# A change to a kernel

A Trainium2 kernel in Tile for eight cores. Each change is traced through the code before it is run; then its result is given, and at the end why.

## The inputs

From the reference program:

~~~python
D_MODEL = 1024
BATCH = 1
SEQ = 256
DEPTH = 1
DEC_BATCH = 1
DEC_SEQ = 512
PAST_LEN = 128
D_REC = 512
N_REC_HEADS = 8
REC_HEAD = D_REC // N_REC_HEADS
CONV_W = 4
CONV_LEFT = 2
LRU_C = 8.0
D_SGU = 512
N_SGU_HEADS = 8
SGU_HEAD = D_SGU // N_SGU_HEADS
CHUNK = 128
D_MIX = D_REC + D_SGU
D_IN = 2 * D_REC + 2 * D_SGU
N_GROUPS = 4
N_EXP_PER_GROUP = 4
N_EXPERTS = N_GROUPS * N_EXP_PER_GROUP
TOP_K = 2
D_EXPERT = 512
D_PLE = 256
EPS = 1e-6
kernel_name = "hymba_style_rglru_sgu_hiermoe_encoder"
~~~

The reference program's inputs, by name, type and shape, before any split over the cores:

~~~text
x_prompt: bfloat16 [1, 256, 1024]
x_sample: bfloat16 [1, 512, 1024]
p_prompt: bfloat16 [1, 1, 256, 256]
p_sample: bfloat16 [1, 1, 512, 256]
g_mix: bfloat16 [1, 1024]
w_in: bfloat16 [1, 1024, 2048]
conv_w: bfloat16 [1, 4, 512]
conv_b: bfloat16 [1, 512]
lru_w_a: bfloat16 [1, 2, 8, 64, 64]
lru_b_a: bfloat16 [1, 2, 512]
lru_w_x: bfloat16 [1, 2, 8, 64, 64]
lru_b_x: bfloat16 [1, 2, 512]
lru_lambda: bfloat16 [1, 2, 512]
sgu_ln_g: bfloat16 [1, 512]
sgu_ln_b: bfloat16 [1, 512]
sgu_w_s: bfloat16 [1, 8, 128, 128]
sgu_b_s: bfloat16 [1, 8, 128]
g_rec_out: bfloat16 [1, 512]
g_sgu_out: bfloat16 [1, 512]
w_out: bfloat16 [1, 1024, 1024]
g_ffn: bfloat16 [1, 1024]
w_router_group: bfloat16 [1, 1024, 4]
b_router_group: bfloat16 [1, 4]
w_router_expert: bfloat16 [1, 1024, 16]
b_router_expert: bfloat16 [1, 16]
w_exp_gate: bfloat16 [1, 16, 1024, 512]
w_exp_up: bfloat16 [1, 16, 1024, 512]
w_exp_down: bfloat16 [1, 16, 512, 1024]
g_ple: bfloat16 [1, 1024]
w_ple_gate: bfloat16 [1, 1024, 1024]
w_ple_proj: bfloat16 [1, 256, 1024]
g_final: bfloat16 [1024]
~~~

## The kernel

This version passes the check below.

~~~python
import concourse.bass as bass
import concourse.tile as tile
from concourse import mybir
from concourse.masks import make_identity
F32 = mybir.dt.float32
BF = mybir.dt.bfloat16
ALU = mybir.AluOpType
AF = mybir.ActivationFunctionType
AX = mybir.AxisListType
GROUPS = [list(range(8))]
EPS = 1e-6
W = 28
HW = W // 2
NS = 8 * W
def input_shard_spec():
    c8 = ("core_a", "core_b", "hbm")
    return {
        "p_prompt": (None, None, c8, None),
        "p_sample": (None, None, c8, None),
        "conv_w": (None, None, c8),
        "conv_b": (None, c8),
        "lru_w_a": (None, None, c8, None, None),
        "lru_b_a": (None, None, c8),
        "lru_w_x": (None, None, c8, None, None),
        "lru_b_x": (None, None, c8),
        "lru_lambda": (None, None, c8),
        "sgu_ln_g": (None, c8),
        "sgu_ln_b": (None, c8),
        "sgu_w_s": (None, c8, None, None),
        "sgu_b_s": (None, c8, None),
    }
def kernel(tc, ins, outs):
    nc = tc.nc
    from contextlib import ExitStack
    with ExitStack() as st:
        body(nc, tc, ins, outs, st)
def body(nc, tc, ins, outs, st):
    sb = st.enter_context(tc.sbuf_pool(name="sb", bufs=1))
    pp = st.enter_context(tc.psum_pool(name="ps", bufs=8))
    sgs = st.enter_context(tc.sbuf_pool(name="sgs", bufs=3))
    def ps(shape, dt=F32):
        return pp.tile(shape, dt, name="bank")
    shared = {"x_sb": "A", "fin_all": "A", "xT": "B", "z0": "B", "z1": "c1b", "zz1": "c1b", "zz2": "c2", "h": "c2",
              "tr": "c3", "hT": "c3", "ti": "c4", "y0": "c4", "av": "c5", "h2": "c5", "bv": "c6", "th": "c6",
              "dg": "c7", "vh": "c4b", "y1": "c7", "xs0": "c8", "xs1": "c6", "hg": "c9", "xr1": "c4b", "win": "c8", "junkV": "c9", "a2": "c10", "t": "c10"}
    def T(name, shape, dt=F32):
        return sb.tile(shape, dt, name=name, tag=shared.get(name, name))
    def dep(later, earlier):
        tc.add_manual_dep(later.ins, earlier.ins.name,
                          mybir.DependencyInfo(mybir.DependencyClass.Sync, mybir.DependencyReason.DATA))
    man = tc.manual_schedule()
    man.__enter__()
    x_sb = T("x_sb", [128, 6, 1024], BF)
    xs_v = ins["x_sample"][0].rearrange("(i p) d -> p i d", p=128)
    nc.sync.dma_start(x_sb[:, 0:2, :], ins["x_prompt"][0].rearrange("(i p) d -> p i d", p=128))
    nc.sync.dma_start(x_sb[:, 2:4, :], xs_v[:, 0:2, :])
    gmix = T("gmix", [128, 8], BF)
    nc.sync.dma_start(gmix[:], ins["g_mix"][0].rearrange("(k p) -> p k", p=128), allow_slow_non_contiguous=True)
    pid = nc.partition_id()
    win = T("win", [128, 8, 4, 64], BF)
    win_v = ins["w_in"][0].rearrange("(k p) n -> p k n", p=128)
    for slot, q in enumerate((0, 2, 1, 3)):
        nc.scalar.dma_start(win[:, :, slot], win_v[:, :, bass.ds(pid * 64 + q * 512, 64)])
    small = T("small", [128, 3], BF)
    ident = T("ident", [128, 128], BF)
    make_identity(nc, ident[:])
    cw = T("cw", [64, 4], BF)
    cb = T("cb", [128, 2], BF)
    cbv = ins["conv_b"][0].rearrange("(c o) -> c o", o=1)
    wa = T("wa", [128, 64], BF)
    wx = T("wx", [128, 64], BF)
    ws = T("ws", [128, 128], BF)
    lnb = T("lnb", [128, 64], BF)
    bs = T("bs", [1, 128], BF)
    nc.gpsimd.dma_start(small[:, 2:3], ins["lru_lambda"][0].rearrange("d (c o) -> (d c) o", o=1))
    nc.gpsimd.dma_start(ws[:], ins["sgu_w_s"][0, 0])
    nc.gpsimd.dma_start(lnb[:], ins["sgu_ln_b"][0:1, :].to_broadcast([128, 64]))
    nc.gpsimd.dma_start(bs[:], ins["sgu_b_s"][0])
    nc.gpsimd.dma_start(wa[:], ins["lru_w_a"][0, :, 0].rearrange("d i j -> (d i) j"))
    nc.gpsimd.dma_start(wx[:], ins["lru_w_x"][0, :, 0].rearrange("d i j -> (d i) j"))
    nc.gpsimd.dma_start(x_sb[:, 4:6, :], xs_v[:, 2:4, :])
    ones = T("ones", [128, 512], BF)
    nc.vector.memset(ones[:], 1.0)
    onesf = T("onesf", [128, 128])
    nc.vector.memset(onesf[:], 1.0)
    mhalf = T("mhalf", [128, 8])
    nc.vector.memset(mhalf[:], -0.5)
    zz1 = T("zz1", [128, 776], BF)
    nc.vector.memset(zz1[:, 0:2], 0.0)
    nc.vector.memset(zz1[:, 258:260], 0.0)
    nc.vector.memset(zz1[:, 772:773], 0.0)
    bind = T("bind", [128, 2], BF)
    nc.vector.memset(bind[:], 0.0)
    nc.vector.memset(bind[0:64, 0:1], 1.0)
    nc.vector.memset(bind[64:128, 1:2], 1.0)
    spe = T("spe", [128, 4])
    nc.scalar.activation(spe[:, 3:4], mhalf[:, 0:1], AF.Ln, scale=-2.0)
    def warm(n, rhs):
        pw = ps([128, rhs.shape[-1]])
        for i in range(n):
            nc.tensor.matmul(pw[:], ones[0:rhs.shape[0], 0:128], rhs, start=True, stop=True)
    warm(9, ones[:])
    epst = T("epst", [128, 1])
    nc.vector.memset(epst[:], EPS)
    euler = T("euler", [128, 1])
    nc.vector.memset(euler[:], 2.718281828459045)
    wout = T("wout", [128, 8, 1024], BF)
    wo_v = ins["w_out"][0].rearrange("(s r c) n -> s c r n", s=2, c=64)
    gcat = T("gcat", [128, 8], BF)
    xown = T("xown", [96, 1024], BF)
    p_sb = T("p_sb", [96, 256], BF)
    gffn = T("gffn", [96, 1024], BF)
    gple = T("gple", [96, 1024], BF)
    gfin = T("gfin", [96, 1024], BF)
    wr = T("wr", [128, 8, 20], BF)
    br = T("br", [96, 20], BF)
    w1 = T("w1", [128, 2, 8, 512], BF)
    w3 = T("w3", [128, 2, 8, 512], BF)
    w2 = T("w2", [128, 2, 4, 1024], BF)
    wproj = T("wproj", [128, 2, 1024], BF)
    wple = T("wple", [128, 8, 1024], BF)
    def load_expert(dst, src, e, parts=2, after=None):
        v = ins[src][0, bass.ds(pid * 2 + e, 1)].rearrange("o (k p) n -> p (o k) n", p=128)
        n = v.shape[1] // parts
        for i in range(parts):
            d = nc.sync.dma_start(dst[:, e, i * n:i * n + n], v[:, i * n:i * n + n])
            if after is not None:
                dep(d, after)
    xT = T("xT", [128, 8, 768], BF)
    ssq = T("ssq", [128, 6])
    rs = T("rs", [128, 6])
    junkA = T("junkA", [128, 1024], BF)
    junkV = T("junkV", [128, 1024], BF)
    dg = T("dg", [128, 6, 128])
    zz2 = T("zz2", [128, 768])
    g2 = T("g2", [128, 768], BF)
    gsq = T("gsq", [128, 768], BF)
    u = T("u", [128, 768], BF)
    vt = T("vt", [128, 6, 64], BF)
    stt = T("stt", [128, 12])
    spm = T("spm", [128, 1])
    cwf = T("cwf", [64, 4])
    cbf = T("cbf", [128, 2])
    dcw = T("dcw", [64, 4, 2, 64], BF)
    halfi = T("halfi", [128, 2, 64], BF)
    hb = T("hb", [128, 2])
    spr = T("spr", [128, 1])
    wsT = T("wsT", [128, 128], BF)
    B2 = T("B2", [128, 128])
    off = (2, 260, 516)
    seqs = ((0, 256, 2), (256, 512, 260))
    xc = T("xc", [128, 768], BF)
    tr = T("tr", [128, 768])
    ti = T("ti", [128, 768])
    av = T("av", [128, 768])
    a2 = T("a2", [128, 768])
    bv = T("bv", [128, 768])
    hh_ = T("hh_", [128, 768], BF)
    yT = T("yT", [128, 8, 96], BF)
    ysl = (yT[:, :, 0:32], yT[:, :, 32:96])
    p1, p2, pS = {}, {}, {}
    def rev(t0, n):
        return slice(t0 + n - 1, t0 - 1 if t0 else None, -1)
    def own(ap, n):
        return ap.rearrange("c (s f) -> c s f", s=8)
    def transpose_x(j):
        for i in (2 * j, 2 * j + 1):
            pt = ps([128, 8, 128], BF)
            for k in range(8):
                nc.tensor.transpose(pt[:, k, :], x_sb[:, i, k * 128:(k + 1) * 128], ident[:])
            ev = nc.vector.tensor_copy(xT[:, :, i * 128:(i + 1) * 128], pt[:])
        return ev
    def sumsq(i, dve=False):
        if dve:
            nc.vector.tensor_tensor_reduce(junkV[:], x_sb[:, i, :], x_sb[:, i, :], 1.0, 0.0, ALU.mult, ALU.add, ssq[:, i:i + 1])
        else:
            nc.scalar.activation(junkA[:], x_sb[:, i, :], AF.Square, accum_out=ssq[:, i:i + 1])
    def scale_rows(j):
        js = slice(2 * j, 2 * j + 2)
        nc.vector.tensor_scalar(ssq[:, js], ssq[:, js], 1.0 / 1024, EPS, ALU.mult, ALU.add)
        nc.gpsimd.tensor_tensor(rs[:, js], ssq[:, js], mhalf[:, 0:2], ALU.pow)
    def scale_mm(j):
        S = ps([128, 256])
        for ii in range(2):
            i = 2 * j + ii
            nc.vector.tensor_scalar(dg[:, i, :], ident[:], rs[:, i:i + 1], None, ALU.mult)
            nc.tensor.matmul(S[:, ii * 128:(ii + 1) * 128], onesf[:], dg[:, i, :], start=True, stop=True)
        Ss = T("Ss%d" % (j % 2), [128, 256])
        nc.scalar.copy(Ss[:], S[:])
        pS[j] = Ss
    def z_mm(j, m):
        p = ps([128, 256])
        for k in range(8):
            nc.tensor.matmul(p[:], win[:, k, 2 * m:2 * m + 2, :].rearrange("p q c -> p (q c)"),
                             xT[:, k, j * 256:(j + 1) * 256], start=k == 0, stop=k == 7)
        (p1, p2)[m][j] = p
    def z_out(j, m):
        if m:
            cs = slice(j * 256, (j + 1) * 256)
            nc.vector.tensor_tensor(zz2[:, cs], p2[j][:], pS[j][:], ALU.mult)
            nc.scalar.activation(g2[:, cs], zz2[:, cs], AF.Gelu_apprx_tanh)
            nc.gpsimd.tensor_tensor(gsq[64:128, cs], g2[64:128, cs], g2[64:128, cs], ALU.mult)
        else:
            nc.vector.tensor_tensor(zz1[:, off[j]:off[j] + 256], p1[j][:], pS[j][:], ALU.mult)
    def gelu_u(j):
        nc.scalar.activation(u[64:128, j * 256:(j + 1) * 256], zz1[64:128, off[j]:off[j] + 256], AF.Gelu_apprx_tanh)
    def stats_mm(j):
        pst = pstat[0]
        js = slice(2 * j, 2 * j + 2)
        pv = ps([128, 2, 64], BF)
        for ii in range(2):
            ts = slice((2 * j + ii) * 128, (2 * j + ii + 1) * 128)
            nc.tensor.transpose(pv[:, ii, :], g2[64:128, ts], ident[64:128, 64:128])
            nc.tensor.matmul(pst[:, 2 * j + ii:2 * j + ii + 1], g2[64:128, ts], ones[64:128, 0:1], start=True, stop=True)
        for ii in range(2):
            i = 2 * j + ii
            nc.tensor.matmul(pst[:, 6 + i:7 + i], gsq[64:128, i * 128:(i + 1) * 128], ones[64:128, 0:1], start=True, stop=True)
        return pv
    def conv(q, c0, c1):
        t0, n, o = seqs[q]
        m = c1 - c0
        pc = ps([128, m])
        for k in range(4):
            nc.tensor.matmul(pc[:], dcw[:, k].rearrange("p a c -> p (a c)"), zz1[0:64, o - 2 + c0 + k:o - 2 + c0 + k + m],
                             start=k == 0, stop=k == 3)
        nc.scalar.activation(xc[0:64, t0 + c0:t0 + c1], pc[0:64, :], AF.Identity, bias=cbf[0:64, 0:1])
        last = t0 + n - 1 - c1
        nc.vector.tensor_scalar(xc[64:128, t0 + n - 1 - c0:last if last >= 0 else None:-1], pc[64:128, :], cbf[64:128, 0:1], None, ALU.add)
    def gates(q):
        t0, n, o = seqs[q]
        s = slice(t0, t0 + n)
        for (dst, w, b) in ((tr, wa, 0), (ti, wx, 1)):
            pr = ps([128, n])
            nc.tensor.matmul(pr[0:64, :], w[0:64, :], xc[0:64, s], start=True, stop=True)
            nc.tensor.matmul(pr[64:128, :], w[64:128, :], xc[64:128, s], start=True, stop=True)
            nc.scalar.activation(dst[:, s], pr[:], AF.Tanh, bias=hb[:, b:b + 1], scale=0.5)
        nc.vector.scalar_tensor_tensor(bv[:, s], ti[:, s], 1.0, xc[:, s], ALU.add, ALU.mult)
    def decay(q):
        t0, n, o = seqs[q]
        s = slice(t0, t0 + n)
        nc.scalar.activation(av[:, s], tr[:, s], AF.Exp, bias=spm[:], scale=spm[:])
        nc.vector.scalar_tensor_tensor(a2[:, s], av[:, s], 1.0, av[:, s], ALU.min, ALU.mult)
        nc.vector.tensor_scalar(a2[:, s], a2[:, s], 1.0, None, ALU.min)
    def root(q):
        t0, n, o = seqs[q]
        s = slice(t0, t0 + n)
        nc.scalar.activation(a2[:, s], a2[:, s], AF.Sqrt, bias=1.0, scale=-1.0)
    def scan(q):
        t0, n, o = seqs[q]
        s = slice(t0, t0 + n)
        nc.vector.tensor_tensor(bv[:, s], bv[:, s], a2[:, s], ALU.mult)
        nc.vector.tensor_tensor_scan(hh_[:, s], av[:, s], bv[:, s], 0.0, ALU.mult, ALU.add)
        ph = ps([64, n])
        nc.tensor.matmul(ph[:], halfi[:, 0, :], hh_[:, s], start=True, stop=False)
        nc.tensor.matmul(ph[:], halfi[:, 1, :], hh_[:, rev(t0, n)], start=False, stop=True)
        return ph
    def rec_out(q, ph):
        t0, n, o = seqs[q]
        nc.vector.tensor_tensor(ysl[q][0:64], own(ph[:], n), own(g2[0:64, t0:t0 + n], n), ALU.mult)
    def win_scale(slot, eng):
        eng.tensor_tensor(win[:, :, slot], win[:, :, slot], gmix[:].unsqueeze(2).to_broadcast([128, 8, 64]), ALU.mult)
    def sgu_mm(q):
        t0, n, o = seqs[q]
        pm = ps([128, n])
        for i in range(n // 128):
            nc.tensor.matmul(pm[64:128, i * 128:(i + 1) * 128], vh[:, t0 // 128 + i, :], wsT[:], start=True, stop=True)
        return pm
    def sgu_out(q, pm):
        t0, n, o = seqs[q]
        s = slice(t0, t0 + n)
        nc.vector.scalar_tensor_tensor(sgt[64:128, s].rearrange("c (i t) -> c i t", t=128),
                                       pm[64:128, :].rearrange("c (i t) -> c i t", t=128), cbf[64:128, 1:2],
                                       B2[64:128, :].unsqueeze(1).to_broadcast([64, n // 128, 128]), ALU.mult, ALU.add)
        nc.gpsimd.tensor_tensor(ysl[q][64:128], own(sgt[64:128, s], n), own(u[64:128, s], n), ALU.mult)
    sgt = T("sgt", [128, 768], BF)
    vh = T("vh", [128, 6, 64], BF)
    def recurrence_constants():
        nc.vector.tensor_copy(cwf[:], cw[:])
        nc.vector.tensor_copy(cbf[:, 0:1], cb[:, 0:1])
        nc.vector.tensor_copy(cbf[64:128, 1:2], cb[64:128, 1:2])
        for k in range(4):
            nc.vector.tensor_scalar(dcw[:, k], ident[0:64, 0:64].unsqueeze(1).to_broadcast([64, 2, 64]), cwf[:, k:k + 1], None, ALU.mult)
    def recurrence_constants2():
        nc.vector.tensor_scalar(halfi[:].rearrange("p a c -> p (a c)"), ident[:], 0.5, None, ALU.mult)
        nc.vector.tensor_scalar(hb[:], small[:, 0:2], 0.5, None, ALU.mult)
        nc.vector.tensor_scalar(spr[:], small[:, 2:3], -1.0, 0.0, ALU.mult, ALU.max)
        nc.vector.tensor_tensor(spr[:], spr[:], spe[:, 2:3], ALU.add)
        nc.vector.tensor_scalar(spm[:], spr[:], -4.0, None, ALU.mult)
    ev = transpose_x(0)
    sumsq(0)
    sumsq(1)
    for j, k in ((0, "lru_b_a"), (1, "lru_b_x")):
        dep(nc.sync.dma_start(small[:, j:j + 1], ins[k][0].rearrange("d (c o) -> (d c) o", o=1)), ev)
    nc.sync.dma_start(cw[:], ins["conv_w"][0].rearrange("k c -> c k"), allow_slow_non_contiguous=True)
    nc.sync.dma_start(cb[0:64, 0:1], cbv)
    nc.sync.dma_start(cb[64:128, 0:1], cbv)
    nc.sync.dma_start(cb[64:128, 1:2], ins["sgu_ln_g"][0].rearrange("(c o) -> c o", o=1))
    for s_ in range(2):
        for hf in range(2):
            nc.sync.dma_start(wout[s_ * 64:s_ * 64 + 64, hf * 4:hf * 4 + 4], wo_v[s_][:, hf * 4:hf * 4 + 4])
    nc.sync.dma_start(gcat[0:64, :], ins["g_rec_out"][0].rearrange("(r c) -> c r", c=64), allow_slow_non_contiguous=True)
    nc.sync.dma_start(gcat[64:128, :], ins["g_sgu_out"][0].rearrange("(r c) -> c r", c=64), allow_slow_non_contiguous=True)
    load_expert(w1, "w_exp_gate", 0)
    scale_rows(0)
    transpose_x(1)
    warm(9, ones[:])
    win_scale(0, nc.vector)
    win_scale(1, nc.vector)
    sumsq(2)
    sumsq(3)
    z_mm(0, 0)
    scale_rows(1)
    nc.vector.scalar_tensor_tensor(spe[:, 0:1], small[:, 2:3], -1.0, small[:, 2:3], ALU.mult, ALU.min)
    nc.gpsimd.tensor_tensor(spe[:, 1:2], euler[:], spe[:, 0:1], ALU.pow)
    win_scale(2, nc.vector)
    win_scale(3, nc.vector)
    z_mm(1, 0)
    nc.scalar.activation(spe[:, 2:3], spe[:, 1:2], AF.Ln, bias=1.0)
    scale_mm(0)
    z_mm(0, 1)
    recurrence_constants()
    scale_mm(1)
    z_out(0, 0)
    sumsq(4)
    sumsq(5)
    transpose_x(2)
    z_out(1, 0)
    scale_rows(2)
    z_out(0, 1)
    z_mm(1, 1)
    z_mm(2, 1)
    z_out(1, 1)
    scale_mm(2)
    conv(0, 0, 256)
    z_mm(2, 0)
    recurrence_constants2()
    gelu_u(0)
    z_out(2, 1)
    conv(1, 0, 255)
    pstat = [ps([128, 12])]
    pv0 = stats_mm(0)
    pv1 = stats_mm(1)
    z_out(2, 0)
    gates(0)
    pv2 = stats_mm(2)
    nc.vector.tensor_copy(stt[:], pstat[0][:])
    st_all = T("st_all", [128, 8, 12])
    with tc.collective(replica_groups=GROUPS, shared_outs=[st_all[:]], sems=1) as cc:
        cc.remote_dma_broadcast_einops(st_all[:], stt[:], remote_sem=cc.sems[0], repeat="R p f -> S p R f")
        cc.wait_inc(cc.sems[0], 16, acquire=[st_all[:]])
    conv(1, 255, 512)
    gelu_u(1)
    gelu_u(2)
    gcf = T("gcf", [128, 8])
    nc.vector.tensor_copy(gcf[:], gcat[:])
    pws = ps([128, 128], BF)
    nc.tensor.transpose(pws[:], ws[:], ident[:])
    for j, pv in enumerate((pv0, pv1, pv2)):
        nc.vector.tensor_copy(vt[:, 2 * j:2 * j + 2, :], pv[:])
    nc.vector.tensor_copy(wsT[:], pws[:])
    warm(2, ones[:])
    sts = T("sts", [128, 12])
    got_stats = nc.vector.tensor_reduce(sts[:], st_all[:].rearrange("p r s -> p s r"), AX.X, ALU.add)
    nc.vector.tensor_scalar(sts[:], sts[:], 1.0 / 512, None, ALU.mult)
    var = T("var", [128, 6])
    nc.vector.tensor_tensor(var[:], sts[:, 0:6], sts[:, 0:6], ALU.mult)
    nc.vector.tensor_tensor(var[:], sts[:, 6:12], var[:], ALU.subtract)
    nc.vector.tensor_scalar(var[:], var[:], 0.0, EPS, ALU.max, ALU.add)
    rstd = T("rstd", [128, 6])
    nc.gpsimd.tensor_tensor(rstd[:], var[:], mhalf[:, 0:6], ALU.pow)
    gates(1)
    pB = ps([128, 128])
    nc.tensor.matmul(pB[64:128, :], lnb[:], wsT[:], start=True, stop=False)
    nc.tensor.matmul(pB[64:128, :], ones[0:1, 0:64], bs[:], start=False, stop=True)
    nc.vector.tensor_copy(B2[64:128, :], pB[64:128, :])
    for i in range(6):
        nc.vector.tensor_scalar(vh[:, i, :], vt[:, i, :], sts[:, i:i + 1], rstd[:, i:i + 1], ALU.subtract, ALU.mult)
    decay(1)
    decay(0)
    root(1)
    root(0)
    for r in range(5):
        nc.scalar.mul(wout[:, r], wout[:, r], gcf[:, r:r + 1])
    pm0 = sgu_mm(0)
    pm1 = sgu_mm(1)
    ph1 = scan(1)
    sgu_out(0, pm0)
    sgu_out(1, pm1)
    warm(4, ones[:])
    ph0 = scan(0)
    rec_out(1, ph1)
    rec_out(0, ph0)
    utri = T("utri", [96, 96], BF)
    nc.gpsimd.memset(utri[:], 0.0)
    nc.gpsimd.affine_select(out=utri[:], in_=utri[:], compare_op=ALU.is_ge, fill=1.0, base=0,
                            pattern=[[-1, 96]], channel_multiplier=1)
    iota1 = T("iota1", [96, W], BF)
    nc.gpsimd.iota(iota1[:], [[1, W]], base=1, channel_multiplier=0, allow_small_or_imprecise_dtypes=True)
    late = [(xown[0:32, :], ins["x_prompt"][0, bass.ds(pid * 32, 32), :]),
            (xown[32:96, :], ins["x_sample"][0, bass.ds(pid * 64, 64), :]),
            (gffn[:], ins["g_ffn"][0:1, :].to_broadcast([96, 1024])),
            (wr[:, :, 0:4], ins["w_router_group"][0].rearrange("(k p) e -> p k e", p=128)),
            (wr[:, :, 4:20], ins["w_router_expert"][0].rearrange("(k p) e -> p k e", p=128)),
            (br[:, 0:4], ins["b_router_group"][0:1, :].to_broadcast([96, 4])),
            (br[:, 4:20], ins["b_router_expert"][0:1, :].to_broadcast([96, 16])),
            (p_sb[0:32, :], ins["p_prompt"][0, 0]), (p_sb[32:96, :], ins["p_sample"][0, 0])]
    for (d_, s_) in late:
        dep(nc.sync.dma_start(d_, s_, allow_slow_non_contiguous=True), got_stats)
    dep(nc.sync.dma_start(wproj[:], ins["w_ple_proj"][0].rearrange("(k p) n -> p k n", p=128)), got_stats)
    load_expert(w3, "w_exp_up", 0, after=got_stats)
    mg = T("mg", [128, 8, 96], BF)
    with tc.collective(replica_groups=GROUPS, shared_outs=[mg[:]], sems=1) as cc:
        cc.remote_dma_broadcast_einops(mg[:], yT[:], remote_sem=cc.sems[0], rearrange="R P S F -> S P R F")
        cc.wait_inc(cc.sems[0], 16, acquire=[mg[:]])
    warm(7, yT[:].rearrange("p s f -> p (s f)")[:, 0:512])
    for r in range(5, 8):
        nc.vector.tensor_scalar(wout[:, r], wout[:, r], gcf[:, r:r + 1], None, ALU.mult)
    msq = T("msq", [128, 8, 96], BF)
    got_mg = nc.vector.tensor_tensor(msq[:], mg[:], mg[:], ALU.mult)
    load_expert(w2, "w_exp_down", 0, after=got_mg)
    load_expert(w1, "w_exp_gate", 1, after=got_mg)
    h = T("h", [96, 1024])
    hg = T("hg", [96, 1024], BF)
    hgT = T("hgT", [128, 8, 96], BF)
    sq1 = T("sq1", [96, 4])
    s2 = T("s2", [96, 2])
    pab = {}
    def wout_mm(n, lo, hi):
        ns = slice(n * 256, (n + 1) * 256)
        if lo == 0:
            pab[n] = (ps([96, 256]), ps([96, 256]))
        pa, pb = pab[n]
        for r in range(lo, hi):
            nc.tensor.matmul(pa[:], mg[0:64, r, :], wout[0:64, r, ns], start=r == 0, stop=r == 7)
            nc.tensor.matmul(pb[:], mg[64:128, r, :], wout[64:128, r, ns], start=r == 0, stop=r == 7)
    def h_out(n):
        ns = slice(n * 256, (n + 1) * 256)
        pa, pb = pab[n]
        nc.vector.scalar_tensor_tensor(h[:, ns], pa[:], s2[:, 0:1], xown[:, ns], ALU.mult, ALU.add)
        nc.vector.scalar_tensor_tensor(h[:, ns], pb[:], s2[:, 1:2], h[:, ns], ALU.mult, ALU.add)
        if n == 3:
            nc.vector.tensor_tensor(hg[:, 768:896], h[:, 768:896], gffn[:, 768:896], ALU.mult)
            nc.gpsimd.tensor_tensor(hg[:, 896:1024], h[:, 896:1024], gffn[:, 896:1024], ALU.mult)
        else:
            nc.gpsimd.tensor_tensor(hg[:, ns], h[:, ns], gffn[:, ns], ALU.mult)
        nc.scalar.activation(junkA[0:96, ns], h[:, ns], AF.Square, accum_out=sq1[:, n:n + 1])
    def hg_tr(n):
        pt = ps([128, 2, 96], BF)
        for k in range(2):
            nc.tensor.transpose(pt[:, k, :], hg[:, n * 256 + k * 128:n * 256 + (k + 1) * 128], ident[0:96, 0:96])
        nc.scalar.copy(hgT[:, 2 * n:2 * n + 2, :], pt[:])
    wout_mm(0, 0, 5)
    pss = ps([96, 2])
    for r in range(8):
        nc.tensor.matmul(pss[:], msq[:, r, :], bind[:], start=r == 0, stop=r == 7)
    sm = T("sm", [96, 2])
    nc.scalar.activation(sm[:], pss[:], AF.Sqrt, bias=epst[0:96, :], scale=1.0 / 512)
    nc.vector.reciprocal(s2[:], sm[:])
    wout_mm(0, 5, 8)
    h_out(0)
    wout_mm(1, 0, 8)
    h_out(1)
    wout_mm(2, 0, 8)
    hg_tr(0)
    h_out(2)
    wout_mm(3, 0, 8)
    hg_tr(1)
    h_out(3)
    pT = T("pT", [128, 2, 96], BF)
    ppt = ps([128, 2, 96], BF)
    for k in range(2):
        nc.tensor.transpose(ppt[:, k, :], p_sb[:, k * 128:(k + 1) * 128], ident[0:96, 0:96])
    hg_tr(2)
    nc.scalar.copy(pT[:], ppt[:])
    hg_tr(3)
    def rms(sq, nm):
        m = T("m" + nm, [96, 1])
        nc.vector.tensor_reduce(m[:], sq[:], AX.X, ALU.add)
        nc.vector.tensor_scalar(m[:], m[:], 1.0 / 1024, EPS, ALU.mult, ALU.add)
        r = T("r" + nm, [96, 1])
        nc.gpsimd.tensor_tensor(r[:], m[:], mhalf[0:96, 0:1], ALU.pow)
        return r
    r1 = rms(sq1, "f")
    pl = ps([96, 20])
    for k in range(8):
        nc.tensor.matmul(pl[:], hgT[:, k, :], wr[:, k, :], start=k == 0, stop=k == 7)
    lg = T("lg", [96, 20])
    nc.vector.scalar_tensor_tensor(lg[:], pl[:], r1[:], br[:], ALU.mult, ALU.add)
    t = T("t", [96, 1024], BF)
    nc.scalar.mul(t[:], hg[:], r1[:])
    gm = T("gm", [96, 2])
    nc.vector.tensor_reduce(gm[:, 0:1], lg[:, 0:4], AX.X, ALU.max)
    pen = T("pen", [96, 4])
    nc.vector.tensor_scalar(pen[:], lg[:, 0:4], gm[:, 0:1], -1e30, ALU.is_lt, ALU.mult)
    le = T("le", [96, 16])
    nc.vector.tensor_tensor(le[:].rearrange("p (g e) -> p g e", g=4), lg[:, 4:20].rearrange("p (g e) -> p g e", g=4),
                            pen[:].unsqueeze(2).to_broadcast([96, 4, 4]), ALU.add)
    m8 = T("m8", [96, 8])
    nc.vector.max(m8[:], le[:])
    mask = T("mask", [96, 16], BF)
    nc.vector.tensor_scalar(mask[:], le[:], m8[:, 1:2], None, ALU.is_ge)
    proj = T("proj", [96, 1024])
    pj = [ps([96, 512]) for n in range(2)]
    for n in range(2):
        for k in range(2):
            nc.tensor.matmul(pj[n][:], pT[:, k, :], wproj[:, k, n * 512:(n + 1) * 512], start=k == 0, stop=k == 1)
    ppos = ps([96, 16])
    nc.tensor.matmul(ppos[:], utri[:], mask[:], start=True, stop=True)
    posm = T("posm", [96, 8, 2], BF)
    nc.vector.scalar_tensor_tensor(posm[:].rearrange("p d e -> p (d e)"), ppos[:], 1.0, mask[:], ALU.add, ALU.mult)
    warm(3, ones[:])
    P = T("P", [96, 2, 8, W], BF)
    for e in range(2):
        nc.vector.tensor_tensor(P[:, e], iota1[:].unsqueeze(1).to_broadcast([96, 8, W]),
                                posm[:, :, e:e + 1].to_broadcast([96, 8, W]), ALU.is_equal)
    for n in range(2):
        nc.scalar.mul(proj[:, n * 512:(n + 1) * 512], pj[n][:], 0.5)
    xr = [T("xr%d" % e, [128, 2, 8, 4, W], BF) for e in range(2)]
    with tc.collective(replica_groups=GROUPS, shared_outs=[xr[0][:], xr[1][:]], sems=3) as cc:
        for e in range(2):
            xs = T("xs%d" % e, [128, 2, 8, 4, W], BF)
            for kk in range(4):
                pg = ps([128, 2, 8, W])
                for k in range(2):
                    nc.tensor.matmul(pg[:, k].rearrange("p d w -> p (d w)"), t[:, (2 * kk + k) * 128:(2 * kk + k + 1) * 128],
                                     P[:, e].rearrange("p d w -> p (d w)"), start=True, stop=True)
                ev = nc.vector.tensor_copy if kk % 2 else nc.scalar.copy
                k2 = 2 * (kk % 2)
                ev(xs[:, kk // 2, :, k2:k2 + 2, :].rearrange("p d k w -> p k d w"), pg[:])
                if kk % 2:
                    cc.remote_dma_broadcast_einops(xr[e][:, kk // 2].rearrange("p r k w -> p r (k w)"),
                                                   xs[:, kk // 2].rearrange("p r k w -> p r (k w)"),
                                                   remote_sem=cc.sems[kk // 2 if e == 0 else 2], rearrange="R P S F -> S P R F")
        cc.wait_inc(cc.sems[0], 16, acquire=[xr[0][:, 0]])
        cc.wait_inc(cc.sems[1], 16, acquire=[xr[0][:, 1]])
        cc.wait_inc(cc.sems[2], 32, acquire=[xr[1][:]])
    nc.vector.tensor_scalar(gm[:, 1:2], gm[:, 0:1], -1.0, None, ALU.mult)
    nm1 = T("nm1", [96, 1])
    nc.vector.tensor_scalar(nm1[:], m8[:, 0:1], -1.0, None, ALU.mult)
    ge = T("ge", [96, 4])
    gs = T("gs", [96, 1])
    nc.scalar.activation(ge[:], lg[:, 0:4], AF.Exp, bias=gm[:, 1:2], accum_out=gs[:])
    ex = T("ex", [96, 16])
    nc.scalar.activation(ex[:], le[:], AF.Exp, bias=nm1[:])
    sx = T("sx", [96, 16])
    es = T("es", [96, 1])
    nc.vector.scalar_tensor_tensor(sx[:], le[:], m8[:, 1:2], ex[:], ALU.is_ge, ALU.mult, accum_out=es[:])
    den = T("den", [96, 1])
    nc.vector.tensor_tensor(den[:], es[:], gs[:], ALU.mult)
    nc.vector.reciprocal(den[:], den[:])
    gate = T("gate", [96, 8, 2], BF)
    nc.vector.tensor_scalar(gate[:].rearrange("p r e -> p (r e)"), sx[:], den[:], None, ALU.mult)
    ovg = T("ovg", [96, 16])
    nc.vector.scalar_tensor_tensor(ovg[:], posm[:].rearrange("p d e -> p (d e)"), float(W),
                                   gate[:].rearrange("p d e -> p (d e)"), ALU.is_gt, ALU.mult)
    pcnt = ps([1, 16])
    nc.tensor.matmul(pcnt[:], ones[0:96, 0:1], mask[:], start=True, stop=True)
    cntf = T("cntf", [1, 1])
    nc.vector.tensor_reduce(cntf[:], pcnt[:], AX.X, ALU.max)
    cnti = T("cnti", [1, 1], mybir.dt.int32)
    nc.vector.tensor_copy(cnti[:], cntf[:])
    Pg = T("Pg", [96, 2, 2, 8, HW], BF)
    PTg = T("PTg", [8 * HW, 4, 96], BF)
    for e in range(2):
        for a in range(2):
            nc.vector.tensor_tensor(Pg[:, e, a], P[:, e, :, a * HW:(a + 1) * HW], gate[:, :, e:e + 1].to_broadcast([96, 8, HW]), ALU.mult)
    hT = T("hT", [128, 2, 4, NS], BF)
    z = [T("z%d" % e, [8 * HW, 2, 2, 512], BF) for e in range(2)]
    y = [T("y%d" % e, [8 * HW, 2, 2, 512], BF) for e in range(2)]
    first = [None]
    def gate_up(e):
        xv = [xr[e][:, k // 4, :, k % 4].rearrange("p r (a b) -> p a r b", a=2) for k in range(8)]
        for m in range(4):
            pgu = ps([128, 2, NS])
            ms_ = slice(m * 128, (m + 1) * 128)
            for j, w in enumerate((w1, w3)):
                for k in range(8):
                    mm = nc.tensor.matmul(pgu[:, j, :].rearrange("p (a r b) -> p a r b", a=2, r=8), w[:, e, k, ms_], xv[k],
                                          start=k == 0, stop=k == 7)
                    first[0] = first[0] or mm
            sg = sgs.tile([128, NS], BF, name="sg")
            nc.scalar.activation(sg[:], pgu[:, 0, :], AF.Silu)
            nc.vector.tensor_tensor(hT[:, e, m, :], sg[:], pgu[:, 1, :], ALU.mult)
    def down(e, n):
        for a in range(2):
            py = ps([8 * HW, 512])
            for m in range(4):
                nc.tensor.matmul(py[:], hT[:, e, m, a * 8 * HW:(a + 1) * 8 * HW], w2[:, e, m, n * 512:(n + 1) * 512],
                                 start=m == 0, stop=m == 3)
            ev = nc.vector.tensor_copy if a else nc.scalar.copy
            ev(y[e][:, n, a], py[:])
    def send(cc, e, n, sem):
        cc.remote_dma_broadcast_einops(z[e][:, n].rearrange("p a f -> p (a f)"), y[e][:, n].rearrange("p a f -> p (a f)"),
                                       remote_sem=sem, rearrange="R (S w) f -> S (R w) f")
    warm(4, t[:, 0:512])
    gate_up(0)
    load_expert(w3, "w_exp_up", 1, after=first[0])
    load_expert(w2, "w_exp_down", 1, after=first[0])
    for hf in range(4):
        nc.sync.dma_start(wple[:, 2 * hf:2 * hf + 2], ins["w_ple_gate"][0].rearrange("(k p) n -> p k n", p=128)[:, 2 * hf:2 * hf + 2])
    nc.sync.dma_start(gple[:], ins["g_ple"][0:1, :].to_broadcast([96, 1024]))
    nc.sync.dma_start(gfin[:], ins["g_final"].rearrange("(o n) -> o n", o=1).to_broadcast([96, 1024]))
    ptg = ps([8 * HW, 4, 96], BF)
    for e in range(2):
        for a in range(2):
            nc.tensor.transpose(ptg[:, 2 * e + a, :], Pg[:, e, a].rearrange("p d b -> p (d b)"), ident[0:96, 0:96])
    nc.vector.tensor_copy(PTg[:], ptg[:])
    with tc.collective(replica_groups=GROUPS, shared_outs=[z[0][:]], sems=1) as cc:
        for n in range(2):
            down(0, n)
            send(cc, 0, n, cc.sems[0])
        cc.wait_inc(cc.sems[0], 32, acquire=[z[0][:]])
    gate_up(1)
    with tc.collective(replica_groups=GROUPS, shared_outs=[z[1][:]], sems=2) as cc:
        for n in range(2):
            down(1, n)
            send(cc, 1, n, cc.sems[n])
        for n in range(2):
            cc.wait_inc(cc.sems[n], 16, acquire=[z[1][:, n]])
    count = nc.values_load(cnti[0:1, 0:1], min_val=0, max_val=96)
    with tc.If(count > W):
        tT = T("tT", [128, 8, 96], BF)
        ptt = ps([128, 8, 96], BF)
        for k in range(8):
            nc.tensor.transpose(ptt[:, k, :], t[:, k * 128:(k + 1) * 128], ident[0:96, 0:96])
        nc.vector.tensor_copy(tT[:], ptt[:])
        hTf = T("hTf", [128, 4, 96], BF)
        sgf = T("sgf", [128, 96], BF)
        ovt = T("ovt", [96, 16])
        with tc.For_i(0, 16, 1) as ex_:
            for (dst, src) in ((w1, "w_exp_gate"), (w3, "w_exp_up"), (w2, "w_exp_down")):
                nc.sync.dma_start(dst[:, 0], ins[src][0, bass.ds(ex_, 1)].rearrange("o (k p) n -> p (o k) n", p=128))
            for m in range(4):
                pf = [ps([128, 96]) for j in range(2)]
                for j, w in enumerate((w1, w3)):
                    for k in range(8):
                        nc.tensor.matmul(pf[j][:], w[:, 0, k, m * 128:(m + 1) * 128], tT[:, k, :], start=k == 0, stop=k == 7)
                nc.scalar.activation(sgf[:], pf[0][:], AF.Silu)
                nc.vector.tensor_tensor(hTf[:, m, :], sgf[:], pf[1][:], ALU.mult)
            for n in range(2):
                pd = ps([96, 512])
                for m in range(4):
                    nc.tensor.matmul(pd[:], hTf[:, m, :], w2[:, 0, m, n * 512:(n + 1) * 512], start=m == 0, stop=m == 3)
                nc.vector.scalar_tensor_tensor(h[:, n * 512:(n + 1) * 512], pd[:], ovg[:, 0:1], h[:, n * 512:(n + 1) * 512], ALU.mult, ALU.add)
            nc.vector.tensor_copy(ovt[:], ovg[:])
            nc.vector.tensor_copy(ovg[:, 0:15], ovt[:, 1:16])
    h2 = T("h2", [96, 1024])
    t2 = T("t2", [96, 1024], BF)
    t2T = T("t2T", [128, 8, 96], BF)
    sq2 = T("sq2", [96, 4])
    pc0 = [ps([96, 512]) for n in range(2)]
    def combine(e, n):
        for a in range(2):
            nc.tensor.matmul(pc0[n][:], PTg[:, 2 * e + a, :], z[e][:, n, a], start=(e == 0 and a == 0), stop=(e == 1 and a == 1))
    combine(0, 0)
    combine(0, 1)
    pq = [ps([96, 512]) for n in range(2)]
    def h2_out(q):
        qs = slice(q * 256, (q + 1) * 256)
        nc.vector.tensor_tensor(h2[:, qs], h[:, qs], pc0[q // 2][:, (q % 2) * 256:(q % 2 + 1) * 256], ALU.add)
        nc.vector.tensor_tensor(t2[:, qs], h2[:, qs], gple[:, qs], ALU.mult)
        nc.scalar.activation(junkA[0:96, qs], h2[:, qs], AF.Square, accum_out=sq2[:, q:q + 1])
    def t2_tr(q):
        pt = ps([128, 2, 96], BF)
        for k in range(2):
            nc.tensor.transpose(pt[:, k, :], t2[:, q * 256 + k * 128:q * 256 + (k + 1) * 128], ident[0:96, 0:96])
        nc.scalar.copy(t2T[:, 2 * q:2 * q + 2, :], pt[:])
    def ple_mm(n, k0, k1):
        for k in range(k0, k1):
            nc.tensor.matmul(pq[n][:], t2T[:, k, :], wple[:, k, n * 512:(n + 1) * 512], start=k == 0, stop=k == 7)
    combine(1, 0)
    h2_out(0)
    h2_out(1)
    warm(3, ones[:, 0:256])
    t2_tr(0)
    t2_tr(1)
    combine(1, 1)
    h2_out(2)
    h2_out(3)
    ple_mm(0, 0, 4)
    t2_tr(2)
    ple_mm(1, 0, 4)
    t2_tr(3)
    ple_mm(0, 4, 8)
    ple_mm(1, 4, 8)
    r2 = rms(sq2, "p")
    r2h = T("r2h", [96, 1])
    nc.vector.tensor_scalar(r2h[:], r2[:], 0.5, None, ALU.mult)
    th = T("th", [96, 1024])
    sq3 = T("sq3", [96, 4])
    fin = T("fin", [96, 4, 256], BF)
    fin_all = T("fin_all", [96, 8, 1024], BF)
    r_all = T("r_all", [96, 8])
    with tc.collective(replica_groups=GROUPS, shared_outs=[fin_all[:], r_all[:]], sems=2) as cc:
        qsl = [slice(q * 256, (q + 1) * 256) for q in range(4)]
        for q in range(4):
            qs = qsl[q]
            nc.scalar.activation(th[:, qs], pq[q // 2][:, (q % 2) * 256:(q % 2 + 1) * 256], AF.Tanh, scale=r2h[:])
            nc.vector.scalar_tensor_tensor(th[:, qs], th[:, qs], 1.0, proj[:, qs], ALU.add, ALU.mult)
            nc.vector.tensor_tensor(h2[:, qs], h2[:, qs], th[:, qs], ALU.add)
            (nc.vector if q == 3 else nc.gpsimd).tensor_tensor(fin[:, q], h2[:, qs], gfin[:, qs], ALU.mult)
            cc.remote_dma_broadcast_einops(fin_all[:, :, qs], fin[:, q], remote_sem=cc.sems[0], repeat="R p f -> S p R f")
            if q:
                nc.scalar.activation(junkA[0:96, qsl[q - 1]], h2[:, qsl[q - 1]], AF.Square, accum_out=sq3[:, q - 1:q])
        nc.scalar.activation(junkA[0:96, qsl[3]], h2[:, qsl[3]], AF.Square, accum_out=sq3[:, 3:4])
        r3 = rms(sq3, "o")
        cc.remote_dma_broadcast_einops(r_all[:], r3[:], remote_sem=cc.sems[1], repeat="R p f -> S p (R f)")
        cc.wait_inc(cc.sems[0], 64, acquire=[fin_all[:]])
        cc.wait_inc(cc.sems[1], 16, acquire=[r_all[:]])
    o0 = outs[0][0].rearrange("(r p) d -> p r d", p=32)
    o1 = outs[1][0].rearrange("(r p) d -> p r d", p=64)
    for (r0, n) in ((0, 1), (1, 1), (2, 2), (4, 2), (6, 2)):
        for r in range(r0, r0 + n):
            nc.vector.tensor_scalar(fin_all[:, r], fin_all[:, r], r_all[:, r:r + 1], None, ALU.mult)
        nc.sync.dma_start(o1[:, r0:r0 + n], fin_all[32:96, r0:r0 + n])
        nc.scalar.dma_start(o0[:, r0:r0 + n], fin_all[0:32, r0:r0 + n])
    man.__exit__(None, None, None)
~~~

## The check

Each version is built for the chip and then run in the instruction-level simulator with its race detector on. The run must end, and the outputs must be finite and agree with the reference within bounds. A version can fail by a data race, a semaphore race, a deadlock, NaN or inf, wrong values, a read of memory that it has not written, or a refusal by the build. The simulator fills memory that was never written with NaN and refuses most reads of bytes that still belong to an earlier tile. Tile gives a tile its slot at its first write; tiles of one tag take their slots in the order in which the code first writes them, while other ready work may be reordered; a deadlock over slots is found when the kernel is built.

## Change 1, to the kernel above

~~~diff
--- before.py
+++ after.py
@@ -508,11 +508,17 @@
     nc.tensor.matmul(ppos[:], utri[:], mask[:], start=True, stop=True)
     posm = T("posm", [96, 8, 2], BF)
     nc.vector.scalar_tensor_tensor(posm[:].rearrange("p d e -> p (d e)"), ppos[:], 1.0, mask[:], ALU.add, ALU.mult)
+    pcnt = ps([1, 16])
+    nc.tensor.matmul(pcnt[:], ones[0:96, 0:1], mask[:], start=True, stop=True)
     warm(3, ones[:])
     P = T("P", [96, 2, 8, W], BF)
     for e in range(2):
         nc.vector.tensor_tensor(P[:, e], iota1[:].unsqueeze(1).to_broadcast([96, 8, W]),
                                 posm[:, :, e:e + 1].to_broadcast([96, 8, W]), ALU.is_equal)
+    cntf = T("cntf", [1, 1])
+    nc.vector.tensor_reduce(cntf[:], pcnt[:], AX.X, ALU.max)
+    cnti = T("cnti", [1, 1], mybir.dt.int32)
+    nc.vector.tensor_copy(cnti[:], cntf[:])
     for n in range(2):
         nc.scalar.mul(proj[:, n * 512:(n + 1) * 512], pj[n][:], 0.5)
     xr = [T("xr%d" % e, [128, 2, 8, 4, W], BF) for e in range(2)]
@@ -534,6 +540,7 @@
         cc.wait_inc(cc.sems[0], 16, acquire=[xr[0][:, 0]])
         cc.wait_inc(cc.sems[1], 16, acquire=[xr[0][:, 1]])
         cc.wait_inc(cc.sems[2], 32, acquire=[xr[1][:]])
+    count = nc.values_load(cnti[0:1, 0:1], min_val=0, max_val=96)
     nc.vector.tensor_scalar(gm[:, 1:2], gm[:, 0:1], -1.0, None, ALU.mult)
     nm1 = T("nm1", [96, 1])
     nc.vector.tensor_scalar(nm1[:], m8[:, 0:1], -1.0, None, ALU.mult)
@@ -553,12 +560,6 @@
     ovg = T("ovg", [96, 16])
     nc.vector.scalar_tensor_tensor(ovg[:], posm[:].rearrange("p d e -> p (d e)"), float(W),
                                    gate[:].rearrange("p d e -> p (d e)"), ALU.is_gt, ALU.mult)
-    pcnt = ps([1, 16])
-    nc.tensor.matmul(pcnt[:], ones[0:96, 0:1], mask[:], start=True, stop=True)
-    cntf = T("cntf", [1, 1])
-    nc.vector.tensor_reduce(cntf[:], pcnt[:], AX.X, ALU.max)
-    cnti = T("cnti", [1, 1], mybir.dt.int32)
-    nc.vector.tensor_copy(cnti[:], cntf[:])
     Pg = T("Pg", [96, 2, 2, 8, HW], BF)
     PTg = T("PTg", [8 * HW, 4, 96], BF)
     for e in range(2):
@@ -587,8 +588,12 @@
             for m in range(4):
                 nc.tensor.matmul(py[:], hT[:, e, m, a * 8 * HW:(a + 1) * 8 * HW], w2[:, e, m, n * 512:(n + 1) * 512],
                                  start=m == 0, stop=m == 3)
-            ev = nc.vector.tensor_copy if a else nc.scalar.copy
-            ev(y[e][:, n, a], py[:])
+            if e and n and a:
+                nc.scalar.copy(y[e][:, n, a, 0:256], py[:, 0:256])
+                nc.vector.tensor_copy(y[e][:, n, a, 256:512], py[:, 256:512])
+            else:
+                ev = nc.vector.tensor_copy if a else nc.scalar.copy
+                ev(y[e][:, n, a], py[:])
     def send(cc, e, n, sem):
         cc.remote_dma_broadcast_einops(z[e][:, n].rearrange("p a f -> p (a f)"), y[e][:, n].rearrange("p a f -> p (a f)"),
                                        remote_sem=sem, rearrange="R (S w) f -> S (R w) f")
@@ -617,7 +622,6 @@
             send(cc, 1, n, cc.sems[n])
         for n in range(2):
             cc.wait_inc(cc.sems[n], 16, acquire=[z[1][:, n]])
-    count = nc.values_load(cnti[0:1, 0:1], min_val=0, max_val=96)
     with tc.If(count > W):
         tT = T("tT", [128, 8, 96], BF)
         ptt = ps([128, 8, 96], BF)
@@ -652,8 +656,6 @@
     def combine(e, n):
         for a in range(2):
             nc.tensor.matmul(pc0[n][:], PTg[:, 2 * e + a, :], z[e][:, n, a], start=(e == 0 and a == 0), stop=(e == 1 and a == 1))
-    combine(0, 0)
-    combine(0, 1)
     pq = [ps([96, 512]) for n in range(2)]
     def h2_out(q):
         qs = slice(q * 256, (q + 1) * 256)
@@ -668,9 +670,11 @@
     def ple_mm(n, k0, k1):
         for k in range(k0, k1):
             nc.tensor.matmul(pq[n][:], t2T[:, k, :], wple[:, k, n * 512:(n + 1) * 512], start=k == 0, stop=k == 7)
+    combine(0, 0)
     combine(1, 0)
     h2_out(0)
     h2_out(1)
+    combine(0, 1)
     warm(3, ones[:, 0:256])
     t2_tr(0)
     t2_tr(1)
~~~

### Trace

1. The hunks, in order.
   - The `pcnt` matmul moves up, ahead of `warm(3, ones[:])` (PSUM tag "bank").
   - `cntf` and `cnti` move up, behind the two `P` writes (own SBUF tags).
   - `count = nc.values_load(...)` goes directly after the `xr` collective.
   - The old count block is removed.
   - In `down`, the e=1, n=1, a=1 evacuation of `py` is split between ScalarE and VectorE.
   - The old `values_load` before `tc.If` is removed.
   - `combine(0, 0)` moves below the helper functions, and `combine(0, 1)` goes after `h2_out(1)` (banks `pc0[0]`, `pc0[1]`).

2. Are the inputs of the early `pcnt` written? It reads `mask`, written by `nc.vector.tensor_scalar(mask[:], le[:], m8[:, 1:2], None, ALU.is_ge)` and already read by the `ppos` matmul above, and `ones`, set near the top. Shapes: lhsT [96,1], rhs [96,16], out [1,16]. This is one start-and-stop group in its own bank. Closed.

3. Can the new bank order cycle? First writes now run `pj[0]`, `pj[1]`, `ppos`, `pcnt`, `pw`, then eight `pg` tiles. Each `pg` holds 2·8·28 = 448 fp32, or 1792 bytes, so one bank. With eight slots, five are taken before the first `pg`. Their releases come from the `proj` scaling on ScalarE, `posm` and the `cntf` reduce on VectorE, and the end of the warm matmuls.
   - VectorE order is `posm`, `P[:,0]`, `P[:,1]`, `cntf`, `cnti`, then odd-kk copies. `cntf` needs only `pcnt`, which PE issued before every `pg`.
   - ScalarE does the `proj` scaling before its even-kk copies, and `pj` precedes all of this on PE.
   - A later `pg` (the last has e=1, kk=3) waits for its slot only on those releases or on copies of earlier `pg` tiles.
   No wait points forward, so there is no slot cycle.

4. Does `values_load` read a written `cnti`? `nc.vector.tensor_copy(cnti[:], cntf[:])` now precedes the `xr` collective, and the load follows it. The tag "cnti" has a single tile, so its bytes are not reused. Each consuming engine's load depends on that one VectorE write, which waits on nothing in the later z exchanges. No cycle arises.

5. Does `count` survive until `tc.If(count > W)`? Between them stand static loops, two collectives and `load_expert` with `pid`. No printed line rewrites it or `cnti`. The values `pid` and `count` live together in the earlier form too, inside the If region. Register handling is not printed beyond that; nothing shown breaks it.

6. Split evacuation: `nc.scalar.copy(y[e][:, n, a, 0:256], py[:, 0:256])` and `nc.vector.tensor_copy(y[e][:, n, a, 256:512], py[:, 256:512])`. For (e,n,a) = (0,0,0) and (1,1,0) the else branch runs; only (1,1,1) splits. Is this a bank conflict? The Trainium skill's PSUM page says two engines reading the same bank and quadrant collide even on disjoint columns, and here both read all four quadrants of one 2 KiB bank. Nothing in the hardware orders ScalarE against VectorE. However, both reads belong to one PSUM tile, and Tile's bank tracker serializes any same-bank pair from two engines within a tensor. The second copy therefore gets a wait on the first. The collision closes, at the price of the intended overlap.

7. Do the halves reach the send? They cover columns 0–255 and 256–511 of `y[1][:, 1, 1]` on 112 partitions. `send(cc, 1, 1, cc.sems[1])` reads all of `y[1][:, 1]`, so it depends on both writers. There is still one broadcast on `sems[1]`, and its wait stays 16. Both engines may read fp32 PSUM and write bf16 SBUF. Closed.

8. Combines. `pc0[0]` gets start at (e=0,a=0) and stop at (1,0,a=1); `h2_out(0)` and `h2_out(1)` read it afterwards. `pc0[1]` starts in the moved `combine(0, 1)`, and `combine(1, 1)` adds with start False, before `h2_out(2)`. Each [96,512] fp32 tile fills one bank, so a start on one cannot clear the other's bits.

9. First-write order at the end: `pc0[0]`, `pc0[1]`, `pw`, two transpose tiles, `pq[0]`. This equals the earlier order, since `combine(0, 1)` still precedes the warm matmuls. VectorE reading `pc0[0]` while PE writes `pc0[1]` touches different banks. The data `PTg`, `z[0]` and `z[1]` are acquired earlier, and the shared tags keep their sequence.

10. Weighing: no fault was followed to a failure. The riskiest new access is the two-engine read of `py`, closed by the tile-level bank serialization of those two lines. The longer-lived `count` is a smaller residual risk. A pass is forecast.

Verdict before the run: it passes the check (chance of passing: 88 in 100).

### Result

The version passed the check.

## Why change 1 passed

A near version deadlocked:

~~~text
concourse.bass_interp.DeadlockException: Deadlock detected!
Tile bank_1120 (needed by I-1118, BassTileConditionalBlock from kernel.py::627) is waiting for a slot of tag 'bank' (without tag= or offset=, a tile's tag is its name) of pool 'ps' (bufs=8); only 2 of that tag's slots are held (by bank_1112, bank_1113), but this control-flow block can't start until as many are free as its body uses.
If the tiles on a line above must be live at the same time, raise bufs= for their tag or give some of them another tag.
Core 0, ins I-1248, InstMatmult from kernel.py::624 deadlocked waiting for instruction I-1118, BassTileConditionalBlock from kernel.py::627 to start in instruction I-1248
[cut]
~~~

From that version to this one:

~~~diff
--- before.py
+++ after.py
@@ -10,5 +10,5 @@
 GROUPS = [list(range(8))]
 EPS = 1e-6
-W = 14
+W = 28
 HW = W // 2
 NS = 8 * W
@@ -589,6 +589,10 @@
                 nc.tensor.matmul(py[:], hT[:, e, m, a * 8 * HW:(a + 1) * 8 * HW], w2[:, e, m, n * 512:(n + 1) * 512],
                                  start=m == 0, stop=m == 3)
-            ev = nc.vector.tensor_copy if a else nc.scalar.copy
-            ev(y[e][:, n, a], py[:])
+            if e and n and a:
+                nc.scalar.copy(y[e][:, n, a, 0:256], py[:, 0:256])
+                nc.vector.tensor_copy(y[e][:, n, a, 256:512], py[:, 256:512])
+            else:
+                ev = nc.vector.tensor_copy if a else nc.scalar.copy
+                ev(y[e][:, n, a], py[:])
     def send(cc, e, n, sem):
         cc.remote_dma_broadcast_einops(z[e][:, n].rearrange("p a f -> p (a f)"), y[e][:, n].rearrange("p a f -> p (a f)"),
@@ -619,10 +623,4 @@
         for n in range(2):
             cc.wait_inc(cc.sems[n], 16, acquire=[z[1][:, n]])
-    pc0 = [ps([96, 512]) for n in range(2)]
-    def combine(e, n):
-        for a in range(2):
-            nc.tensor.matmul(pc0[n][:], PTg[:, 2 * e + a, :], z[e][:, n, a], start=(e == 0 and a == 0), stop=(e == 1 and a == 1))
-    combine(0, 0)
-    combine(0, 1)
     with tc.If(count > W):
         tT = T("tT", [128, 8, 96], BF)
@@ -655,4 +653,8 @@
     t2T = T("t2T", [128, 8, 96], BF)
     sq2 = T("sq2", [96, 4])
+    pc0 = [ps([96, 512]) for n in range(2)]
+    def combine(e, n):
+        for a in range(2):
+            nc.tensor.matmul(pc0[n][:], PTg[:, 2 * e + a, :], z[e][:, n, a], start=(e == 0 and a == 0), stop=(e == 1 and a == 1))
     pq = [ps([96, 512]) for n in range(2)]
     def h2_out(q):
@@ -669,7 +671,9 @@
         for k in range(k0, k1):
             nc.tensor.matmul(pq[n][:], t2T[:, k, :], wple[:, k, n * 512:(n + 1) * 512], start=k == 0, stop=k == 7)
+    combine(0, 0)
     combine(1, 0)
     h2_out(0)
     h2_out(1)
+    combine(0, 1)
     warm(3, ones[:, 0:256])
     t2_tr(0)
~~~

The easiest place to break is around `with tc.If(count > W):`. Its body draws `ptt`, the `pf` pairs and `pd` from pool `ps`, tag `bank`, which has `bufs=8`. By the message, the block "can't start until as many are free as its body uses". That rule comes from the message.

The near version wrote `combine(0, 0)` and `combine(0, 1)` before the If. Their two `pc0` tiles then held slots that only the later `combine(1, …)` and `h2_out` could free, and those stand after the If. The message counts two held slots, `bank_1112` and `bank_1113`: the `pc0` tiles are the only two `bank` tiles written before the If and still read after it. By the hunk's line numbers, the stuck matmul at line 624 is the one in `combine`, and line 627 is `with tc.If(count > W):`. With six free, the block could not start, and the tiles could not be freed before it.

Here `pc0 = [ps([96, 512]) for n in range(2)]` stands after the If, and `combine(0, 0)` is written just ahead of `combine(1, 0)`. A slot is taken at first write, so no `pc0` tile is live across the block. Change 1 moves both combine calls only further down, so this holds.

The moved `pcnt` is read by `nc.vector.tensor_reduce(cntf[:], pcnt[:], AX.X, ALU.max)` well before the If. The split `py` reads share one PSUM tile, so Tile orders them.

The trace in hindsight. Steps 3, 6 and 8 carried the forecast: the new bank order, the two-engine read of `py`, and the combine groups. None of these three reaches a false conclusion. Step 5 has a false sentence: in the earlier form `pid` and `count` do not live together. The last read of `pid` there, in `load_expert(w2, "w_exp_down", 1, after=first[0])`, stands before `values_load`, and nothing in the If reads `pid`. The overlap is new with change 1.

The reasons are incomplete. Step 9 recounts first writes at the end of the kernel, but no step asks whether a `bank` tile is live across `tc.If`, which is what failed the near version.

Step 5 rested partly on register handling that is not printed; the pass shows that `count` served in this run. The pass also settles the early `values_load` and the split evacuation in the simulator. It says nothing of the chip, and the branch with `count` above `W` is not known to have run.

To carry over. When PSUM work is moved around a `tc.If`, list the pool tiles first written before it and last read after it, and check that the block can still start with the slots they leave free.
